# Two-layer transformer trunk: latent and neighbourhood attention, expert-choice MoE, gated embedding

A Trainium2 kernel in Tile, and a series of changes to it. Each change is traced through the code, then its result is given.

The kernel keeps the residual `x` of 512 tokens in SBUF and runs two layers over it: two attention branches, a gated output projection, a mixture of 16 experts that each take 64 tokens, and a gated per-layer embedding. TensorE does the matmuls and transposes into the PSUM pools `psA`, `psS`, `psT` and `psO`, which hold 3, 2, 2 and 1 buffers; VectorE and ScalarE empty them, and GpSimd takes some SBUF-only work. Expert weights stream in through `w_tile`, which draws on the 15 slots of `s8` and on a few early slots in pools that `ft.close()` ends. Expert 0 gathers its tokens with `pos0`, a rank counted directly from the affinities, and the other experts use `pos`. Tile derives the semaphores and slot waits from the tile accesses, and `tc.issue_after` adds issue-order edges for the weight DMAs and the warming matmuls.

## The inputs

The reference program's inputs, by name, type and shape:

~~~text
x: float32 [1, 512, 1024]
p: float32 [2, 1, 512, 256]
norm_mix: float32 [2, 1024]
w_in: float32 [2, 1024, 4256]
na_rpb: float32 [2, 8, 15, 31]
mla_q_norm: float32 [2, 384]
mla_wq_up: float32 [2, 384, 768]
mla_kv_norm: float32 [2, 256]
mla_wkv_up: float32 [2, 256, 1024]
w_na_o: float32 [2, 512, 1024]
w_mla_o: float32 [2, 512, 1024]
w_out: float32 [2, 1024, 1024]
norm_moe: float32 [2, 1024]
w_router: float32 [2, 1024, 16]
moe_w1: float32 [2, 16, 1024, 1024]
moe_w3: float32 [2, 16, 1024, 1024]
moe_w2: float32 [2, 16, 1024, 1024]
norm_ple: float32 [2, 1024]
ple_gate_w: float32 [2, 1024, 1024]
ple_w: float32 [2, 256, 1024]
norm_final: float32 [1024]
~~~

## The kernel

This version passes the check below. Parts that the changes do not touch are left out, as marked.

~~~python
from contextlib import ExitStack
import ml_dtypes
import numpy as np
import concourse.bass as bass
import concourse.tile as tile
from concourse import mybir
from concourse._compat import with_exitstack
F32 = mybir.dt.float32
F32R = mybir.dt.float32r
I32 = mybir.dt.int32
BF16 = mybir.dt.bfloat16
AF = mybir.ActivationFunctionType
ALU = mybir.AluOpType
AX = mybir.AxisListType
PSUM = bass.MemoryType.PSUM
P = 128
D = 1024
S = 512
NE = 16
CAP = 64
NEARLY = 5
ONE = 4
NA_ = 6
RING = 15
BLOCKED = 4
EARLY_END = ONE * 8 + min(ONE, BLOCKED) * 4 - 4
GATHER_B = 8
PLE_AT = 13
SPL = 3
LAST_POOL = (0, 1, 2, 3, 4, 5, 6, 7)
EF = 2
CHAIN = 17
START = 11
WARM = (16, 8)
HP = True
ON_POOL = (0, 1, 2, 3, 4, 5, 6, 7)
OHB = 3
OVER = (6, 4, 4, 4)
GATED = (3, 6)
GW, GH = 64, 8
EPS = 1e-6
WIN = ((0, 192), (64, 256), (192, 256), (320, 192))
MARGIN = (0, 64, 64, 64)
NCH = (2, 3, 3, 2)
FIRST = (0, 0, 1, 2)
BOFF = (0, 192, 192, 448)
SLOT = {(0, 0): 0, (0, 1): 1, (1, 0): 2, (1, 1): 3, (1, 2): 4, (2, 1): 5, (2, 2): 6, (2, 3): 7, (3, 2): 8, (3, 3): 9}
@with_exitstack
def trunk(ctx, tc, a, out, L=2, dbg=None):
    nc = tc.nc
    ve, sc, gp, pe = nc.vector, nc.scalar, nc.gpsimd, nc.tensor
    dma = nc.sync.dma_start
    const = ctx.enter_context(tc.tile_pool(name="const", bufs=1))
    small = ctx.enter_context(tc.tile_pool(name="small", bufs=6))
    s8 = ctx.enter_context(tc.tile_pool(name="s8", bufs=15))
    psA = ctx.enter_context(tc.tile_pool(name="psA", bufs=3, space=PSUM))
    psS = ctx.enter_context(tc.tile_pool(name="psS", bufs=2, space=PSUM))
    psT = ctx.enter_context(tc.tile_pool(name="psT", bufs=2, space=PSUM))
    psO = ctx.enter_context(tc.tile_pool(name="psO", bufs=1, space=PSUM))
    def slot(dt=F32, shape=(P, 4, S)):
        return s8.tile(list(shape), dt, tag="s8", name="s8")
    x = const.tile([P, 4, D], F32, name="x")
    def load_x(c):
        dma(x[:, c, :], a["x"][c * P:(c + 1) * P, :])
    load_x(0)
    def load(name):
        t = const.tile(list(a[name].shape), F32, name=name)
        dma(t, a[name])
        return t
    ident = load("ident")
    def acopy(o, i, scale=1.0):
        sc.activation(o, i, AF.Copy, scale=scale)
    def bc(ap, n):
        return ap.unsqueeze(2).to_broadcast([P, ap.shape[1], n])
    def rstd_of(ss, n, width, scale=1.0):
        with tc.high_priority() if HP else ExitStack():
            return rstd_of_(ss, n, width, scale)
    def rstd_of_(ss, n, width, scale):
        h = small.tile([P, n], F32, tag="rs_h", name="rs_h")
        f = -0.5 / 1.5 ** 6 / scale ** 2
        ve.tensor_scalar(h, ss, f / width, f * EPS, ALU.mult, ALU.add)
        y = small.tile([P, n], F32, tag="rs_y", name="rs_y")
        t = small.tile([P, n], F32, tag="rs_t", name="rs_t")
        a_ = small.tile([P, n], F32, tag="rs_a", name="rs_a")
        def step(t):
            if n == 1:
                ve.scalar_tensor_tensor(t, y, y, h, ALU.mult, ALU.mult)
            else:
                ve.tensor_tensor(t, y, y, ALU.mult)
                ve.tensor_tensor(t, t, h, ALU.mult)
        ve.tensor_scalar(y.bitcast(I32), h.bitcast(I32), -0.5, float(0x5F3759DF - (1 << 22) - (1 << 30)), ALU.mult, ALU.add)
        step(t)
        ve.scalar_tensor_tensor(a_, t, 5 / 3, t, ALU.add, ALU.mult)
        ve.scalar_tensor_tensor(y, a_, 1.25, y, ALU.add, ALU.mult)
        step(t)
        ve.scalar_tensor_tensor(y, t, 2 / 3, y, ALU.add, ALU.mult)
        return y
    def warm(n, after):
        if n:
            ps = psA.tile([P, S], F32, tag="A", name="warm")
            with tc.issue_after(after.ins):
                for _ in range(n):
                    pe.matmul(ps[:, 0:P], ident, x[:, 0, 0:P], start=True, stop=True)
    def split(ps, h, lo):
        acopy(h, ps)
        ve.tensor_sub(lo, ps, h.bitcast(F32))
    def mm3(ps, pairs):
        n = 3 * len(pairs)
        i = 0
        for (sh, sl), (mh, ml) in pairs:
            for s_, m_ in ((sh, mh), (sh, ml), (sl, mh)):
                pe.matmul(ps, s_, m_, start=(i == 0), stop=(i == n - 1))
                i += 1
    first = True
    for l in range(L):
        w_in = a["w_in"][l]
        wst = ExitStack()
        wp = wst.enter_context(tc.tile_pool(name=f"w{l}", bufs=3, reuse_waits="tile"))
        def load_w(src, kc, n):
            raw = wp.tile([P, kc, n], F32, tag="raw", bufs=2, name="raw")
            d = dma(raw, src.rearrange("(k p) n -> p k n", p=P))
            wh = wp.tile([P, kc, n], F32R, tag="wh", name="wh")
            wl = wp.tile([P, kc, n], F32R, tag="wl", name="wl")
            acopy(wh, raw)
            ve.tensor_sub(wl, raw, wh.bitcast(F32))
            return wh, wl, d
        hh = [slot(F32R) for _ in range(2)]
        hl = [slot(F32R) for _ in range(2)]
        hT_h = [hh[k // 4][:, k % 4, :] for k in range(8)]
        hT_l = [hl[k // 4][:, k % 4, :] for k in range(8)]
        with tc.tile_pool(name=f"n{l}", bufs=2, side="right", reuse_waits="tile") as np_:
            grow = np_.tile([P, D], F32, bufs=1, name="grow")
            dma(grow, a["g_mix"][l])
            for c in range(4):
                if first and c:
                    load_x(c)
                ss = small.tile([P, 1], F32, tag="ss", name="ss")
                xn = np_.tile([P, D], F32, tag="xn", name="xn")
# ... lines 139 to 142 left out
                for q in range(2):
                    ps = psT.tile([P, 4, P], F32, tag="T", name="tp")
# ... lines 145 to 150 left out
        def w_cols(c0, n):
            return [load_w(w_in[i * 512:(i + 1) * 512, c0:c0 + n], 4, n) for i in range(2)]
        def tok_proj(c0, n, sink):
            w = w_cols(c0, n)
            for cc in range(2):
                ps = psA.tile([P, 2, 256], F32, tag="A", name="tokp")
                for j in range(2):
                    c = 2 * cc + j
                    mm3(ps[:, j, :n], [((hT_h[k][:, c * P:(c + 1) * P], hT_l[k][:, c * P:(c + 1) * P]),
                                        (w[k // 4][0][:, k % 4, :], w[k // 4][1][:, k % 4, :])) for k in range(8)])
                sink(2 * cc, ps)
        def t_proj(c0, sink):
            w = w_cols(c0, 256)
            for j in range(2):
                ps = psA.tile([P, S], F32, tag="A", name="tp_")
                mm3(ps, [((w[k // 4][0][:, k % 4, j * P:(j + 1) * P], w[k // 4][1][:, k % 4, j * P:(j + 1) * P]),
                          (hT_h[k], hT_l[k])) for k in range(8)])
                sink(j, ps)
        lt = ExitStack()
        lp = lt.enter_context(tc.tile_pool(name=f"lat{l}", bufs=1, side="right", reuse_waits="tile"))
        lat = lp.tile([P, 4, 704], F32, name="lat")
        tq = lp.tile([P, 2, S], F32, name="tq")
# ... lines 173 to 179 left out
            def halves(j):
                for i in range(2):
                    yield 2 * j + i, slice(64 * i, 64 * i + 64), slice(64 - 64 * i, 128 - 64 * i)
            def sink_q(j, ps):
                for i, r, o in halves(j):
                    acopy(q4[r, i, :], ps[r, :], 0.125)
                    ve.scalar_tensor_tensor(q4[o, i, :], ps[r, :], 0.125, q4[r, i, :].bitcast(F32), ALU.mult, ALU.subtract)
            def sink_k(j, ps):
                for i, r, o in halves(j):
                    acopy(k4[r, i, :], ps[r, :])
                    acopy(k4[o, i, :], ps[r, :])
                    ve.tensor_sub(kl[r, j, :], ps[r, :], k4[r, i, :].bitcast(F32))
# ... lines 192 to 194 left out
        ss = small.tile([P, 8], F32, tag="ss8", name="ss8")
        for c in range(4):
            junk = lp.tile([P, 384], F32, tag="junk", bufs=2, name="junk")
            sc.activation(junk, lat[:, c, 0:384], AF.Square, accum_out=ss[:, c:c + 1])
            junk = lp.tile([P, 384], F32, tag="junk", bufs=2, name="junk")
# ... lines 200 to 202 left out
        latn = lp.tile([P, 4, 640], F32, name="latn")
        kr = lp.tile([P, 4, 4, 32], F32, name="kr")
        t0 = lp.tile([P, 4, 32], F32, name="t0")
        t1 = lp.tile([P, 4, 32], F32, name="t1")
# ... lines 207 to 216 left out
        for k in range(5):
            ps = psT.tile([P, S], F32, tag="T", name="tp")
# ... lines 219 to 223 left out
        krT = psT.tile([P, S], F32, tag="T", name="krT")
# ... lines 225 to 229 left out
        for g in range(4):
            w = load_w(a["wq_up"][l][:, g * 256:(g + 1) * 256], 3, 256)
            for j in range(2):
                ps = psA.tile([P, S], F32, tag="A", name="qup")
# ... lines 234 to 240 left out
        for g in range(2):
            w = load_w(a["wkv_up"][l][:, g * 256:(g + 1) * 256], 2, 256)
            for j in range(2):
                ps = psA.tile([P, S], F32, tag="A", name="kup")
# ... lines 245 to 249 left out
        for g in range(2):
            w = load_w(a["wkv_up"][l][:, 512 + g * 256:512 + (g + 1) * 256], 2, 256)
            for cc in range(2):
                ps = psA.tile([P, 2, 256], F32, tag="A", name="vup")
# ... lines 254 to 260 left out
        def put_y(o, yh, yl):
            acopy(yh, o)
            ve.tensor_sub(yl, o, yh.bitcast(F32))
        with tc.tile_pool(name=f"mla{l}", bufs=2, side="right", reuse_waits="tile") as ap_:
            for pr in range(4):
                for half in range(2):
                    pts = []
                    for hh_ in range(2):
                        h = 2 * pr + hh_
                        pt = ap_.tile([P, 4, 256], F32, tag="pt", bufs=4, name="pt")
                        for cc in range(2):
                            c = 2 * half + cc
                            s = psS.tile([P, S], F32, tag="S", name="s")
                            pe.matmul(s, qx[h // 4][:, h % 4, c * P:(c + 1) * P], kx[h // 4][:, h % 4, :], start=True, stop=True)
                            nm = small.tile([P, 1], F32, tag="nm", name="nm")
                            ve.tensor_reduce(nm, s, AX.X, ALU.max, negate=True)
                            sm = small.tile([P, 1], F32, tag="sm", name="sm")
                            pr_ = ap_.tile([P, S], F32, tag="p", bufs=4, name="p")
                            sc.activation(pr_, s, AF.Exp, bias=nm, accum_out=sm)
                            rs = small.tile([P, 1], F32, tag="rs", name="rs")
                            ve.reciprocal(rs, sm)
                            gp.tensor_scalar(pr_, pr_, rs, 1.0, ALU.mult, ALU.mult)
                            tp = psT.tile([P, 4, P], F32, tag="T", name="tp")
# ... lines 284 to 287 left out
                    o = psO.tile([P, 256], F32, tag="O", name="o")
# ... lines 289 to 302 left out
        mp = mt.enter_context(tc.tile_pool(name=f"m{l}", bufs=3, side="right", reuse_waits="tile"))
        with tc.tile_pool(name=f"na{l}", bufs=2, side="right", reuse_waits="tile") as ap_:
            pad = [ap_.tile([P, NCH[c] * P], F32, tag=f"pad{c}", bufs=1, name=f"pad{c}") for c in range(4)]
            for b in pad:
                gp.memset(b, 0.0)
            for pr in range(4):
                pts = []
                for hh_ in range(2):
                    h = 2 * pr + hh_
                    r = slice(hh_ * 64, hh_ * 64 + 64)
                    bias = ap_.tile([P, 640], F32, tag="bias", name="bias")
                    sc.dma_start(bias, a["bias"][l, h])
                    pt = ap_.tile([P, 10, P], F32, tag="pt", bufs=3, name="pt")
                    for c in range(4):
                        k0, kn = WIN[c]
                        s = psS.tile([P, 256], F32, tag="S", name="s")
# ... lines 319 to 322 left out
                        sb = ap_.tile([P, 256], F32, tag="sb", bufs=3, name="sb")
                        nm = small.tile([P, 1], F32, tag="nm", name="nm")
                        ve.tensor_tensor_reduce(out=sb[:, :kn], in0=s[:, :kn], in1=bias[:, BOFF[c]:BOFF[c] + kn], scale=-1.0,
                                                scalar=3.0e38, op0=ALU.add, op1=ALU.min, accum_out=nm)
                        sm = small.tile([P, 1], F32, tag="sm", name="sm")
                        sc.activation(sb[:, :kn], sb[:, :kn], AF.Exp, scale=-1.0, bias=nm, accum_out=sm)
                        rs = small.tile([P, 1], F32, tag="rs", name="rs")
# ... lines 330 to 333 left out
                        tp = psT.tile([P, 3, P], F32, tag="T", name="tp")
# ... lines 335 to 339 left out
                o = psO.tile([P, S], F32, tag="O", name="o")
# ... lines 341 to 352 left out
        for br, (g0, wo, yh, yl) in enumerate(((2240, a["w_mla_o"][l], yb_h, yb_l), (3264, a["w_na_o"][l], ya_h, ya_l))):
            for g in range(4):
                sg = []
                def gate(j, ps):
                    t = mp.tile([P, S], F32, tag="sg", name="sg")
                    sc.activation(t, ps, AF.Tanh, scale=0.5)
                    sg.append(t)
                t_proj(g0 + g * 256, gate)
                w = load_w(wo[:, g * 256:(g + 1) * 256], 4, 256)
                for j in range(2):
                    m = 2 * g + j
                    ps = psA.tile([P, S], F32, tag="A", name="op")
# ... lines 365 to 369 left out
                    else:
                        ve.scalar_tensor_tensor(sg[j], sg[j], 1.0, ps, ALU.add, ALU.mult)
                        ve.tensor_tensor(sg[j], sg[j], tbm, ALU.add)
                        mh, ml = m_h[m // 4][:, m % 4, :], m_l[m // 4][:, m % 4, :]
                        acopy(mh, sg[j])
# ... lines 375 to 377 left out
        rp = rt.enter_context(tc.tile_pool(name=f"r{l}", bufs=1, side="right", reuse_waits="tile"))
        lg = psO.tile([P, 4, NE], F32, tag="O", name="lg")
        ss = small.tile([P, 4, 4], F32, tag="ss16", name="ss16")
        gates = []
        for g in range(4):
            w = [load_w(a["w_out"][l][i * 512:(i + 1) * 512, g * 256:(g + 1) * 256], 4, 256) for i in range(2)]
            gates.append(w[1][2])
            for cc in range(2):
                ps = psA.tile([P, 2, 256], F32, tag="A", name="xo")
                for j in range(2):
                    c = 2 * cc + j
                    mm3(ps[:, j, :], [((m_h[k // 4][:, k % 4, c * P:(c + 1) * P], m_l[k // 4][:, k % 4, c * P:(c + 1) * P]),
                                       (w[k // 4][0][:, k % 4, :], w[k // 4][1][:, k % 4, :])) for k in range(8)])
                xv = x[:, 2 * cc:2 * cc + 2, g * 256:(g + 1) * 256]
                ve.scalar_tensor_tensor(xv, ps, 0.5, xv, ALU.mult, ALU.add)
                for c in (2 * cc, 2 * cc + 1):
                    junk = rp.tile([P, 256], F32, tag="junk", bufs=2, name="junk")
                    sc.activation(junk, x[:, c, g * 256:(g + 1) * 256], AF.Square, accum_out=ss[:, c, g:g + 1])
            for k in (2 * g, 2 * g + 1):
                ps = psT.tile([P, S], F32, tag="T", name="tp")
                for c in range(4):
                    pe.transpose(ps[:, c * P:(c + 1) * P], x[:, c, k * P:(k + 1) * P], ident)
                t = rp.tile([P, S], F32, tag="h2", bufs=3, name="h2")
                if k % 2:
                    sc.activation(t, ps, AF.Identity, scale=gains[:, 1, l, k:k + 1])
                else:
                    ve.tensor_scalar(t, ps, gains[:, 1, l, k:k + 1], None, ALU.mult)
                for c in range(4):
                    m_lg = pe.matmul(lg[:, c, :], t[:, c * P:(c + 1) * P], wr[:, l, k, :], start=(k == 0 and c == 0),
                              stop=(k == 7), skip_group_check=True)
        rt.close()
        wst.close()
        if dbg and l == 0:
            dma(dbg["x1"].rearrange("(c p) d -> p c d", p=P), x)
        et = ExitStack()
        ep = et.enter_context(tc.tile_pool(name=f"e{l}", bufs=2, reuse_waits="tile"))
        rt = ExitStack()
        rp = rt.enter_context(tc.tile_pool(name=f"g{l}", bufs=1, side="right", reuse_waits="tile"))
        kt = ExitStack()
        kp = kt.enter_context(tc.tile_pool(name=f"k{l}", bufs=1, side="right", reuse_waits="tile"))
        ft = ExitStack()
        fw = ft.enter_context(tc.tile_pool(name=f"f{l}", bufs=NEARLY - EF, reuse_waits="tile"))
        fw2 = ft.enter_context(tc.tile_pool(name=f"ff{l}", bufs=EF, reuse_waits="tile"))
        nw = [0, None]
        def w_tile(src):
            i = nw[0]
            nw[0] += 1
            j = (i - START) % (RING + NEARLY)
            early = j < NEARLY and START <= i < EARLY_END
            if i in (0,) + GATED:
                nw[1] = gates[1 + (i >= GATED[0]) + (i >= GATED[1])]
            t = ((fw2 if j < EF else fw) if early else s8).tile([P, 2, D], F32, tag="w" if early else "s8", name="w")
            with tc.issue_after(nw[1].ins):
                d = dma(t, src.rearrange("(k p) n -> p k n", p=P))
                if START <= i < CHAIN:
                    nw[1] = d
            return t
        before = kp.tile([P, 4, S], BF16, name="before")
        sc.dma_start(before, a["before"])
        s4_ = small.tile([P, 4], F32, tag="s4_", name="s4_")
        ve.tensor_reduce(s4_, ss, AX.X, ALU.add)
        rx = rstd_of(s4_, 4, D)
        lgs = ep.tile([P, 4, NE], F32, bufs=1, name="lgs")
        aff = ep.tile([P, 4, NE], F32, bufs=1, name="aff")
        pos = ep.tile([P, 4, NE], F32, bufs=1, name="pos")
        ve.tensor_tensor(lgs, lg, bc(rx, NE), ALU.mult)
        nm = small.tile([P, 4], F32, tag="nm4", name="nm4")
        ve.tensor_reduce(nm, lgs, AX.X, ALU.max, negate=True)
        ve.tensor_tensor(lgs, lgs, bc(nm, NE), ALU.add)
        sc.activation(lgs, lgs, AF.Exp)
        sm = small.tile([P, 4], F32, tag="sm4", name="sm4")
        ve.tensor_reduce(sm, lgs, AX.X, ALU.add)
        ve.reciprocal(sm, sm)
        ve.tensor_tensor(aff, lgs, bc(sm, NE), ALU.mult)
        warm(WARM[1], m_lg)
        rowp = []
        for _ in range(2):
            rowp.append(psT.tile([P, S], F32, tag="T", name="rowp"))
            for c in range(4):
                m = pe.matmul(rowp[-1][:, c * P:(c + 1) * P], aff[:, c, 0:1].to_broadcast([P, P]), ident, start=(c == 0), stop=(c == 3), skip_group_check=True)
        warm(WARM[0], m)
        na = small.tile([P, 4], F32, tag="nm4", name="na")
        ve.tensor_scalar(na, aff[:, :, 0], -2.0 ** 60, None, ALU.mult)
        junk = kp.tile([P, S], F32, tag="row", bufs=3, name="junk")
        junk2 = kp.tile([P, S], F32, tag="row", bufs=3, name="junk2")
        rank = small.tile([P, 2, 4], F32, tag="ss16", name="rank")
        for c in range(4):
            ve.scalar_tensor_tensor(junk, rowp[0], aff[:, c, 0:1], before[:, c, :], ALU.is_equal, ALU.mult, accum_out=rank[:, 0, c:c + 1])
            sc.activation(junk2, rowp[1], AF.Sign, scale=2.0 ** 60, bias=na[:, c:c + 1], accum_out=rank[:, 1, c:c + 1])
        pos0 = ep.tile([P, 4], F32, bufs=1, name="pos0")
        ve.tensor_scalar(pos0, rank[:, 1, :], 0.5, S / 2 + 1.0, ALU.mult, ALU.add)
        ve.tensor_tensor(pos0, pos0, rank[:, 0, :], ALU.add)
        g_moe = gains[:, 1, l, :]
        def gather_one(e):
            s0 = rp.tile([P, 4, CAP], F32, tag="s0", bufs=2, name="s0")
            for c in range(4):
                at = pos[:, c, e:e + 1] if e else pos0[:, c:c + 1]
                ve.tensor_scalar(s0[:, c, :], iota, at, rx[:, c:c + 1], ALU.is_equal, ALU.mult)
            xt = rp.tile([P, S], F32, tag="xt", name="xt")
            xg = rp.tile([P, 4, 2, CAP], F32, tag="xg0", bufs=2, name="xg0")
            g2 = g_moe.rearrange("p (h j) -> p j h", h=2)
            n = 1 if e else 2
            w = S // n
            for i in range(n):
                ps = psS.tile([P, w], F32, tag="S", name="gat")
                for c in range(4):
                    for hf in range(2):
                        pe.matmul(ps[hf * 64:(hf + 1) * 64, :], s0[:, c, :], x[:, c, hf * S + i * w:hf * S + (i + 1) * w],
                                  start=(c == 0), stop=(c == 3))
                xv = xt[:, i * w:(i + 1) * w]
# ... lines 488 to 491 left out
                ps = psT.tile([P, m, 2, CAP], F32, tag="T", name="tp")
# ... lines 493 to 497 left out
        aT = psT.tile([P, S], F32, tag="T", name="aT")
        for c in range(4):
            pe.transpose(aT[:NE, c * P:(c + 1) * P], aff[:, c, :], ident)
        def row():
            return kp.tile([NE, S], F32, tag="row", bufs=3, name="row")
        cur = row()
        ve.tensor_copy(cur.rearrange("e (r c) -> e r c", r=GH), aT[:NE, :].rearrange("e (c r) -> e r c", r=GH))
        for _ in range(CAP // 8):
            m8 = kp.tile([NE, 8], F32, tag="m8", bufs=2, name="m8")
# ... lines 507 to 517 left out
        pT = psT.tile([P, 4, NE], F32, tag="T", name="pT")
# ... lines 519 to 526 left out
        def where(pr):
            sv = qp.tile([P, 4, 2, CAP], F32, tag="oh", bufs=OHB, name="sv")
            for c in range(4):
                ve.tensor_tensor(sv[:, c], bc(pos[:, c, 2 * pr:2 * pr + 2], CAP), iota.unsqueeze(1).to_broadcast([P, 2, CAP]), ALU.is_equal)
            ps = psT.tile([P, S], F32, tag="T", name="tp")
            for c in range(4):
                pe.transpose(ps[:, c * P:(c + 1) * P], sv[:, c].rearrange("p a b -> p (a b)"), ident)
            svT = qp.tile([P, S], F32R, tag="svT", bufs=(NE - BLOCKED) // 2, name="svT")
            acopy(svT, ps)
            ps = psT.tile([P, 2], F32, tag="T", name="val")
            for c in range(4):
                pe.matmul(ps, sv[:, c].rearrange("p a b -> p (a b)"), aff[:, c, 2 * pr:2 * pr + 2], start=(c == 0), stop=(c == 3))
            val = qp.tile([P, 1], F32, tag="val", bufs=(NE - BLOCKED) // 2, name="val")
# ... lines 540 to 543 left out
        def gather(pool, e0, n):
            xg = pool.tile([P, 8, n * CAP], F32, tag="xg", bufs=1, name="xg")
            s = ga.tile([P, 4, n, CAP], F32R, tag="sel", bufs=1, name="sel")
            for c in range(4):
                ve.tensor_tensor(s[:, c], bc(pos[:, c, e0:e0 + n], CAP), iota.unsqueeze(1).to_broadcast([P, n, CAP]), ALU.is_equal)
            for k in range(8):
                xh = ga.tile([P, 4, P], F32R, tag="xh", name="xh")
                xl = ga.tile([P, 4, P], F32R, tag="xl", name="xl")
                for c in range(4):
                    xv = x[:, c, k * P:(k + 1) * P]
                    sc.activation(xh[:, c, :], xv, AF.Identity, scale=rx[:, c:c + 1])
                    ve.scalar_tensor_tensor(xl[:, c, :], xv, rx[:, c:c + 1], xh[:, c, :].bitcast(F32), ALU.mult, ALU.subtract)
                ps = psS.tile([P, n * CAP], F32, tag="S", name="gat")
                for i in range(8):
                    pe.matmul(ps, (xh if i % 2 == 0 else xl)[:, i // 2, :], s[:, i // 2].rearrange("p a b -> p (a b)"),
                              start=(i == 0), stop=(i == 7))
                if k % 2:
                    sc.activation(xg[:, k, :], ps, AF.Identity, scale=g_moe[:, k:k + 1])
                else:
                    ve.tensor_scalar(xg[:, k, :], ps, g_moe[:, k:k + 1], None, ALU.mult)
            return xg
        def hidden(e, xg, new=None):
            t13 = []
            for wsrc in (a["moe_w1"], a["moe_w3"]):
                ps = psA.tile([P, S], F32, tag="A", name="t13")
# ... lines 569 to 575 left out
            u = ep.tile([P, S], F32, tag="u", bufs=1, name="u")
# ... lines 577 to 579 left out
            tp = psT.tile([P, 4, 2, CAP], F32, tag="T", name="gT")
            for q in range(4):
                pe.transpose(tp[:, q].rearrange("p a b -> p (a b)"), u[:, q * P:(q + 1) * P], ident)
            gT = new() if new else ep.tile([P, 4, 2, CAP], F32, tag="gT", name="gT")
            acopy(gT, tp)
            return gT
        def down(e, gT, ob):
            po = psA.tile([P, S], F32, tag="A", name="po")
            for k in range(8):
                if k % 2 == 0:
                    w = w_tile(a["moe_w2"][l, e][k * P:(k + 2) * P, :])
                for hf in range(2):
                    pe.matmul(po[hf * 64:(hf + 1) * 64, :], gT[:, k % 4, k // 4, :], w[:, k % 2, hf * S:(hf + 1) * S],
                              start=(k == 0), stop=(k == 7))
            r = slice(e % 2 * 64, e % 2 * 64 + 64)
            acopy(ob[r, 0:S], po[0:64, :])
            ve.tensor_copy(ob[r, S:D], po[64:128, :])
        def scatter(pr, ob):
            svT, val = where(pr)
            for hf in range(2):
                oh = qp.tile([P, S], F32R, tag="oh", bufs=OHB, name="oh")
                ol = qp.tile([P, S], F32R, tag="oh", bufs=OHB, name="ol")
# ... lines 602 to 604 left out
                for c in range(4):
                    ps = psS.tile([P, S], F32, tag="S", name="sca")
                    pe.matmul(ps, svT[:, c * P:(c + 1) * P], oh, start=True, stop=False)
                    pe.matmul(ps, svT[:, c * P:(c + 1) * P], ol, start=False, stop=True)
                    xv = x[:, c, hf * S:(hf + 1) * S]
                    ve.tensor_tensor(xv, ps, xv, ALU.add)
        obs, products = [], []
        def outputs():
            t = s8.tile([P, 2, D], F32, tag="s8", name="ob")
            obs.extend((t[:, 0, :], t[:, 1, :]))
        room = []
        def kept():
            if not room:
                t = slot(F32, (P, 4, 4, 2, CAP))
                room.extend(t[:, i] for i in range(4))
            return room.pop(0)
        gTs, pw = [], []
        for e in range(ONE):
            gT = hidden(e, xg, kept if e >= BLOCKED else None)
            if e % 4 == 0 and e < BLOCKED:
                outputs()
            if e < ONE - 1:
                with tc.issue_after(products[-1].ins):
                    xg = gather_one(e + 1)
            else:
                ft.close()
                qt = ExitStack()
                qp = qt.enter_context(tc.tile_pool(name=f"q{l}", bufs=2, reuse_waits="tile"))
                gt = ExitStack()
                ga = gt.enter_context(tc.tile_pool(name=f"ga{l}", bufs=2, reuse_waits="tile"))
            if e < BLOCKED:
                down(e, gT, obs[e // 2])
            else:
                gTs.append(gT)
        xgA = gather(ga, ONE, NA_)
        rt.close()
        st, xt_, pt_ = ExitStack(), ExitStack(), ExitStack()
        def load_s(src, k=4):
            raw, h = slot(), slot(F32R)
            lo = slot(F32R) if k == 4 else h[:, k:2 * k, :]
            dma(raw[:, 0:k, :], src.rearrange("(k p) n -> p k n", p=P))
            for i in range(0, k, 2):
                acopy(h[:, i:i + 2, :], raw[:, i:i + 2, :])
                ve.tensor_sub(lo[:, i:i + 2, :], raw[:, i:i + 2, :], h[:, i:i + 2, :].bitcast(F32))
            return h, lo
        for e in range(ONE, NE):
            if e % 4 == 0 and e < BLOCKED:
                outputs()
            if e == GATHER_B:
                xgB = gather(xt_.enter_context(tc.tile_pool(name=f"x{l}", bufs=1, side="right", reuse_waits="tile")), ONE + NA_, NE - ONE - NA_)
            if e == ONE + NA_:
                gt.close()
                pp = pt_.enter_context(tc.tile_pool(name=f"ple{l}", bufs=2, reuse_waits="tile"))
            i = (e - ONE) % NA_
            xg = xgA if e < ONE + NA_ else xgB
            gT = hidden(e, lambda k: xg[:, k, i * CAP:(i + 1) * CAP], kept if e >= BLOCKED else None)
            if e < BLOCKED:
                down(e, gT, obs[e // 2])
            else:
                gTs.append(gT)
            if e == GATHER_B:
                for pr in range(min(e + 1, BLOCKED) // 2):
                    scatter(pr, obs[pr])
            if e % 2 and GATHER_B < e < BLOCKED:
                scatter(e // 2, obs[e // 2])
            if e == PLE_AT:
                pT_ = load_s(a["p"][l], 2)
                for hf in range(2):
                    w = load_s(a["ple_w"][l][:, hf * S:(hf + 1) * S], 2)
                    pw.append(pp.tile([P, 4, S], F32, tag="pw", name="pw"))
                    for c in range(4):
                        ps = psO.tile([P, S], F32, tag="O", name="pw")
                        cs_ = slice(c * P, (c + 1) * P)
                        mm3(ps, [((pT_[0][:, k, cs_], pT_[1][:, k, cs_]), (w[0][:, k, :], w[1][:, k, :])) for k in range(2)])
                        acopy(pw[hf][:, c, :], ps, 0.5)
        xt_.close()
        hp_ = st.enter_context(tc.tile_pool(name=f"hp{l}", bufs=16, side="right", reuse_waits="tile"))
        pairs = range(BLOCKED // 2, NE // 2)
        wheres = [where(pr) for pr in pairs]
        ss = small.tile([P, 4, 4], F32, tag="ss16", name="ss16")
        G = [slot() for _ in range(2)]
        def load_wg(q):
            raw, h, lo = slot(F32, (P, 2, D)), slot(F32R, (P, 2, D)), slot(F32R, (P, 2, D))
            dma(raw, a["ple_gate_w"][l][q * 256:(q + 1) * 256, :].rearrange("(k p) n -> p k n", p=P))
            for k in range(2):
                g = gains[:, 2, l, 2 * q + k:2 * q + k + 1]
                sc.activation(h[:, k, :], raw[:, k, :], AF.Identity, scale=g)
                ve.scalar_tensor_tensor(lo[:, k, :], raw[:, k, :], g, h[:, k, :].bitcast(F32), ALU.mult, ALU.subtract)
            return h, lo
        def product(hps, w, c, hf):
            ps = psA.tile([P, S], F32, tag="A", name="pg")
            hp, cols = hps[c], slice(hf * S, (hf + 1) * S)
            mm3(ps, [((hp[0][:, k, :], hp[1][:, k, :]), (w[0][:, k, cols], w[1][:, k, cols])) for k in range(2)])
            return ps
        todo = []
        for q in range(4):
            cols = slice(q * 256, (q + 1) * 256)
            parts = []
            for n, pr in enumerate(pairs):
                if n == len(pairs) - 2:
                    wg = load_wg(q)
                po = psA.tile([P, 256], F32, tag="A", name="po")
# ... lines 707 to 717 left out
                o = qp.tile([P, 2, 256], F32R, tag="oh", bufs=OHB, name="oh")
# ... lines 719 to 721 left out
                parts += [(sT, o[:, i, :]) for i in range(2)]
                if n % 2 == 0 and n < len(pairs) - 1:
                    continue
                for c in range(0, 4, 2):
                    ps = psS.tile([P, 2, 256], F32, tag="S", name="sca")
                    for j in range(2):
                        for i, (sT, o) in enumerate(parts):
                            pe.matmul(ps[:, j, :], sT[:, (c + j) * P:(c + j + 1) * P], o, start=(i == 0), stop=(i == len(parts) - 1))
                    ve.tensor_tensor(x[:, c:c + 2, cols], ps, x[:, c:c + 2, cols], ALU.add)
                parts = []
            for c in range(4):
                junk = pp.tile([P, S], F32, tag="spl", bufs=SPL, name="junk")
                sc.activation(junk[:, 0:256], x[:, c, cols], AF.Square, accum_out=ss[:, c, q:q + 1])
            if q == 3:
                s4_ = small.tile([P, 4], F32, tag="s4_", name="s4_")
                ve.tensor_reduce(s4_, ss, AX.X, ALU.add)
                r2 = rstd_of(s4_, 4, D, 0.5)
            hps = []
            for c in range(4):
                ps = psT.tile([P, 2, P], F32, tag="T", name="tp")
                for k in range(2):
                    pe.transpose(ps[:, k, :], x[:, c, (2 * q + k) * P:(2 * q + k + 1) * P], ident)
                hp = [hp_.tile([P, 2, P], F32R, tag="hp", name="hp") for _ in range(2)]
                split(ps, *hp)
                hps.append(hp)
            def partial(c, hf, q=q, hps=hps, wg=wg):
                ps, g = product(hps, wg, c, hf), G[hf][:, c, :]
                if q == 0:
                    acopy(g, ps)
                else:
                    ve.tensor_tensor(g, ps, g, ALU.add)
            todo = [lambda c=c, hf=hf, f=partial: f(c, hf) for hf in range(2) for c in range(4)]
        last = l == L - 1
        if last:
            gf = slot()[:, 0:2, :].rearrange("p a b -> p (a b)")
            dma(gf, a["g_final"])
        ts = [slot() for _ in range(2)]
        for c in range(4):
            for hf in range(2):
                ps = product(hps, wg, c, hf)
                t = ts[hf][:, c, :]
                ve.tensor_tensor(t, ps, G[hf][:, c, :], ALU.add)
                sc.activation(t, t, AF.Tanh, scale=r2[:, c:c + 1])
                ve.scalar_tensor_tensor(t, t, 1.0, pw[hf][:, c, :], ALU.add, ALU.mult)
                xv = x[:, c, hf * S:(hf + 1) * S]
                (gp if 2 * c + hf in (LAST_POOL if last else ON_POOL) else ve).tensor_tensor(xv, xv, t, ALU.add)
            if last:
                ss1 = small.tile([P, 1], F32, tag="ss", name="ss")
                t = slot()[:, 0:2, :].rearrange("p a b -> p (a b)")
                sc.activation(t, x[:, c, :], AF.Square, accum_out=ss1)
                r = rstd_of(ss1, 1, D)
                ve.scalar_tensor_tensor(t, x[:, c, :], r, gf, ALU.mult, ALU.mult)
                dma(out[c * P:(c + 1) * P, :], t)
        st.close()
        pt_.close()
        qt.close()
        et.close()
def _grid(a, axis):
    s = a.shape
    a = a.reshape(s[:axis] + (GH, GW) + s[axis + 1:])
    a = np.swapaxes(a, axis, axis + 1)
    return np.ascontiguousarray(a.reshape(s))
def _constants():
    f = np.float32
    t = np.arange(S)
    row, col = t % GH, t // GH
    freqs = (1.0 / (10000.0 ** (np.arange(0, 16, 2, dtype=f) / f(16)))).astype(f)
    cos, sin = [], []
    for pos in (row, col):
        ang = (pos.astype(f)[:, None] * freqs[None, :]).astype(f)
        co, si = np.cos(ang).astype(f), np.sin(ang).astype(f)
        cos += [co, co]
        sin += [-si, si]
    cos, sin = np.concatenate(cos, 1), np.concatenate(sin, 1)
    scale = f(96 ** -0.5)
    one = np.full((64, S), scale, f)
    ca, sa = (cos * scale).T.astype(f), (sin * scale).T.astype(f)
    tq = np.stack([np.concatenate([one, ca, sa]), np.concatenate([ca, sa, one])], 1)
    tk = np.stack([cos, sin], 1).reshape(4, P, 2, 32).transpose(1, 0, 2, 3)
    seq = row * GW + col
    before = ((seq[None, :] < seq[:, None]) - 0.5).astype(ml_dtypes.bfloat16)
    return {
        "before": np.ascontiguousarray(before.reshape(4, P, S).transpose(1, 0, 2)),
        "ident": np.eye(P, dtype=f),
        "tq": np.ascontiguousarray(tq),
        "tk": np.ascontiguousarray(tk),
        "iota": np.tile(np.arange(1, CAP + 1, dtype=f), (P, 1)),
    }
def _swap(w):
    s = w.shape
    return w.reshape(s[:-1] + (2, 2, 8))[..., ::-1, :].reshape(s)
def _bias_index():
    idx = np.full((P, 640), 15 * 31, np.int64)
    cq, r = np.arange(P) // GH, np.arange(P) % GH
    for c in (0, 1, 3):
# ... lines 817 to 820 left out
        start = np.clip(col - 8, 0, GW - 16)
        inside = (kc[None, :] >= start[:, None]) & (kc[None, :] < start[:, None] + 16)
        flat = (kr[None, :] - r[:, None] + 7) * 31 + (kc[None, :] - col[:, None] + 15)
        idx[:, BOFF[c]:BOFF[c] + kn] = np.where(inside, flat, 15 * 31)
    return idx
def _layout(inputs):
    i = {k: np.asarray(v) for k, v in inputs.items()}
    L = i["w_in"].shape[0]
# ... lines 829 to 832 left out
    o["gains"] = np.ascontiguousarray(g.reshape(3, L, 8, P).transpose(3, 0, 1, 2))
    lg = np.concatenate([i["mla_q_norm"], i["mla_kv_norm"]], 1)
    o["lgains"] = np.ascontiguousarray(lg.reshape(L, 5, P).transpose(2, 0, 1))
    o["g_mix"] = np.ascontiguousarray(np.broadcast_to(i["norm_mix"][:, None, :], (L, P, D)))
    o["g_final"] = np.ascontiguousarray(np.broadcast_to(i["norm_final"], (P, D)))
# ... lines 838 to 853 left out
def kernel(**inputs):
# ... lines 855 to 859 left out
    for name, v in arrays.items():
        aps[name] = nc.dram_tensor(f"in_{name}_dram", v.shape, mybir.dt.from_np(v.dtype), kind="ExternalInput").ap()
        maps[f"in_{name}_dram"] = v
    out = nc.dram_tensor("out_0_dram", (S, D), F32, kind="ExternalOutput").ap()
# ... lines 864 to 869 left out
~~~

## The check

Each version is built for the chip and then run in the instruction-level simulator with its race detector on. The run must end, and the outputs must be finite and agree with the reference within bounds. A version can fail by a data race (a PSUM bank conflict among them), a semaphore race, a deadlock, NaN or inf, wrong values, a read of memory that it has not written, or a refusal by the build. The simulator fills memory that was never written with NaN and refuses most reads of bytes that still belong to an earlier tile. Tile gives a tile its slot at its first write; tiles of one tag take their slots in the order in which the code first writes them, while other ready work may be reordered; a deadlock over slots is found when the kernel is built.

## Change 1, to the kernel above

~~~diff
--- before.py
+++ after.py
@@ -27,11 +27,10 @@
 GATHER_B = 8
 PLE_AT = 13
 SPL = 3
-LAST_POOL = (0, 1, 2, 3, 4, 5, 6, 7)
 EF = 2
-CHAIN = 17
+CHAIN = 32
 START = 11
-WARM = (16, 8)
+WARM = (3,)
 HP = True
 ON_POOL = (0, 1, 2, 3, 4, 5, 6, 7)
 OHB = 3
@@ -97,10 +96,10 @@
         return y
     def warm(n, after):
         if n:
-            ps = psA.tile([P, S], F32, tag="A", name="warm")
+            ps = psO.tile([P, S], F32, tag="O", name="warm")
             with tc.issue_after(after.ins):
                 for _ in range(n):
-                    pe.matmul(ps[:, 0:P], ident, x[:, 0, 0:P], start=True, stop=True)
+                    pe.matmul(ps, ident, x[:, 0, 0:S], start=True, stop=True)
     def split(ps, h, lo):
         acopy(h, ps)
         ve.tensor_sub(lo, ps, h.bitcast(F32))
@@ -403,7 +402,7 @@
                 else:
                     ve.tensor_scalar(t, ps, gains[:, 1, l, k:k + 1], None, ALU.mult)
                 for c in range(4):
-                    m_lg = pe.matmul(lg[:, c, :], t[:, c * P:(c + 1) * P], wr[:, l, k, :], start=(k == 0 and c == 0),
+                    pe.matmul(lg[:, c, :], t[:, c * P:(c + 1) * P], wr[:, l, k, :], start=(k == 0 and c == 0),
                               stop=(k == 7), skip_group_check=True)
         rt.close()
         wst.close()
@@ -449,7 +448,6 @@
         ve.tensor_reduce(sm, lgs, AX.X, ALU.add)
         ve.reciprocal(sm, sm)
         ve.tensor_tensor(aff, lgs, bc(sm, NE), ALU.mult)
-        warm(WARM[1], m_lg)
         rowp = []
         for _ in range(2):
             rowp.append(psT.tile([P, S], F32, tag="T", name="rowp"))
@@ -764,7 +762,7 @@
                 sc.activation(t, t, AF.Tanh, scale=r2[:, c:c + 1])
                 ve.scalar_tensor_tensor(t, t, 1.0, pw[hf][:, c, :], ALU.add, ALU.mult)
                 xv = x[:, c, hf * S:(hf + 1) * S]
-                (gp if 2 * c + hf in (LAST_POOL if last else ON_POOL) else ve).tensor_tensor(xv, xv, t, ALU.add)
+                (gp if 2 * c + hf in ON_POOL else ve).tensor_tensor(xv, xv, t, ALU.add)
             if last:
                 ss1 = small.tile([P, 1], F32, tag="ss", name="ss")
                 t = slot()[:, 0:2, :].rearrange("p a b -> p (a b)")
~~~

The change replaces the two `warm` calls by one of three 512-column matmuls into a `psO` tile, raises `CHAIN` to 32, and uses `ON_POOL` in both layers. Two things are to be checked: whether each DMA chained in `w_tile` up to index 31 can get its `s8` or `w` slot without waiting on later work, and whether `lg` is fully read before `warm` writes the single `O` slot.

`CHAIN = 32` makes DMAs 11 to 31 each store themselves in `nw[1]`, so 12 to 31 each follow the DMA one index earlier and all from 32 on follow 31. Indices 11 and 12 take the two `fw2` slots, 13 to 15 the three `fw` slots, 16 to 30 `s8`, and 31 reuses the `fw2` slot of 11. `down` reads each weight tile right after its `w_tile` call, and `hidden` returns only `gT`. One `ob` slot out of 15 outlives its expert here. Every slot wait and every chain edge therefore points to earlier code, so no circle can close.

`lg` is read by `ve.tensor_tensor(lgs, lg, bc(rx, NE), ALU.mult)`. That result leads to `aff`, then to `m`, which `warm` must follow, and the single `O` slot passes on only after that read. The 512 fp32 columns fill one 2 KiB bank, the limit stated in the Trainium skill's page "PSUM — Partial Sum Buffer". Nothing reads the warm tile, and the next printed `O` tile is `pw` at expert 13. `ON_POOL` covers all of 0 to 7, and no use of `m_lg` or `LAST_POOL` remains.

Verdict: it passes the check.

Result: the version passed the check.

## Change 2, to the kernel above

~~~diff
--- before.py
+++ after.py
@@ -416,21 +416,16 @@
         kt = ExitStack()
         kp = kt.enter_context(tc.tile_pool(name=f"k{l}", bufs=1, side="right", reuse_waits="tile"))
         ft = ExitStack()
-        fw = ft.enter_context(tc.tile_pool(name=f"f{l}", bufs=NEARLY - EF, reuse_waits="tile"))
-        fw2 = ft.enter_context(tc.tile_pool(name=f"ff{l}", bufs=EF, reuse_waits="tile"))
-        nw = [0, None]
+        fw = ft.enter_context(tc.tile_pool(name=f"f{l}", bufs=NEARLY, reuse_waits="tile"))
+        nw = [0]
         def w_tile(src):
             i = nw[0]
             nw[0] += 1
-            j = (i - START) % (RING + NEARLY)
-            early = j < NEARLY and START <= i < EARLY_END
-            if i in (0,) + GATED:
-                nw[1] = gates[1 + (i >= GATED[0]) + (i >= GATED[1])]
-            t = ((fw2 if j < EF else fw) if early else s8).tile([P, 2, D], F32, tag="w" if early else "s8", name="w")
-            with tc.issue_after(nw[1].ins):
-                d = dma(t, src.rearrange("(k p) n -> p k n", p=P))
-                if START <= i < CHAIN:
-                    nw[1] = d
+            early = (i - 12) % (RING + NEARLY) < NEARLY and 12 <= i < EARLY_END
+            gate_dma = gates[1 + (i >= GATED[0]) + (i >= GATED[1])]
+            t = (fw if early else s8).tile([P, 2, D], F32, tag="w" if early else "s8", name="w")
+            with tc.issue_after(gate_dma.ins):
+                dma(t, src.rearrange("(k p) n -> p k n", p=P))
             return t
         before = kp.tile([P, 4, S], BF16, name="before")
         sc.dma_start(before, a["before"])
~~~

The change merges `fw2` into one `fw` pool of `NEARLY` buffers, starts early tiles at index 12, and orders every weight DMA only after an entry of `gates`. Two things are to be checked: whether the unchained DMAs of `w_tile` can always obtain their `s8` and `fw` slots without a circular wait, and whether every `fw` tile is requested and used before `ft.close()`.

`gates` receives one DMA per `g in range(4)`, so `gates[1 + (i >= GATED[0]) + (i >= GATED[1])]` reads entries 1, 2 and 3, all issued by earlier code. The `s8` weight tiles are 0 to 11, 17 to 31 and 37 onward. `down` reads each tile right after its call, and `hidden` returns only `gT`. Of 15 slots, `ob` holds one until `scatter`, and `kept` later takes three for twelve experts. The `fw` tiles are 12 to 16 and then 32 to 36, five for five slots, so 32 waits only for readers of 12. A DMA of 12 may pass that of 11, but they use separate pools and each reader waits for its own tile. Slot waits point only to earlier code, so none is circular.

`EARLY_END` is 32 + 16 - 4 = 44, counting eight tiles per `hidden` and four per `down`. Indices 32 to 35 thus belong to `down` of expert 2 and 36 to `hidden` of expert 3. `ft.close()` follows that `hidden`, and all indices from 44 on fail `i < EARLY_END`. Five buffers also occupy the bytes that three plus two did.

Verdict: it passes the check.

Result: the version passed the check.

## Change 3, on top of change 1

~~~diff
--- before.py
+++ after.py
@@ -749,6 +749,11 @@
                 else:
                     ve.tensor_tensor(g, ps, g, ALU.add)
             todo = [lambda c=c, hf=hf, f=partial: f(c, hf) for hf in range(2) for c in range(4)]
+        s4_ = small.tile([P, 4], F32, tag="s4_", name="s4_")
+        ve.tensor_reduce(s4_, ss, AX.X, ALU.add)
+        r = rstd_of(s4_, 4, D)
+        r2 = small.tile([P, 4], F32, tag="s4_", name="s4_")
+        ve.tensor_scalar(r2, r, 0.5, None, ALU.mult)
         last = l == L - 1
         if last:
             gf = slot()[:, 0:2, :].rearrange("p a b -> p (a b)")
@@ -762,7 +767,7 @@
                 sc.activation(t, t, AF.Tanh, scale=r2[:, c:c + 1])
                 ve.scalar_tensor_tensor(t, t, 1.0, pw[hf][:, c, :], ALU.add, ALU.mult)
                 xv = x[:, c, hf * S:(hf + 1) * S]
-                (gp if 2 * c + hf in ON_POOL else ve).tensor_tensor(xv, xv, t, ALU.add)
+                gp.tensor_tensor(xv, xv, t, ALU.add)
             if last:
                 ss1 = small.tile([P, 1], F32, tag="ss", name="ss")
                 t = slot()[:, 0:2, :].rearrange("p a b -> p (a b)")
@@ -797,7 +802,7 @@
     tq = np.stack([np.concatenate([one, ca, sa]), np.concatenate([ca, sa, one])], 1)
     tk = np.stack([cos, sin], 1).reshape(4, P, 2, 32).transpose(1, 0, 2, 3)
     seq = row * GW + col
-    before = ((seq[None, :] < seq[:, None]) - 0.5).astype(ml_dtypes.bfloat16)
+    before = (seq[None, :] < seq[:, None]).astype(ml_dtypes.bfloat16)
     return {
         "before": np.ascontiguousarray(before.reshape(4, P, S).transpose(1, 0, 2)),
         "ident": np.eye(P, dtype=f),
~~~

The change recomputes `r2` after the `q` loop as half of a new `rstd_of` result, issues all final additions on `gp`, and drops the 0.5 subtracted in `before`. Two things are to be checked: whether `pos0` still equals an integer rank that `iota` can match, and whether the new `r2` holds half the reciprocal root in a `s4_` slot that stays valid through the Tanh calls.

`rank[:, 1, c]` sums Sign over 512 columns: G larger affinities minus the smaller ones. With E equal columns, the token itself included, `0.5` times that plus 257 is G + 1 + E/2. `rank[:, 0, c]` adds the sum of `before` over those E columns. In the version it starts from, that sum is T - E/2, where T counts equal tokens with smaller `seq`, so `pos0` is G + 1 + T. The new `before` adds only T, and E/2 stays.

A token with a unique affinity has E = 1 and T = 0, so its `pos0` is G + 1.5. `iota` holds the integers 1 to 64, so `ALU.is_equal` in `gather_one` leaves that token's row of `s0` zero, even for the best token. The `gat` matmuls for expert 0 therefore miss the tokens it should take.

`rstd_of` divides by `scale ** 2` under the root, so half of `r` equals the old `r2` up to rounding. Its `s4_` tile is one of six and is held until the Tanh calls have read it. `ON_POOL` already covered 0 to 7. The lost input of expert 0 makes `x`, and so `out`, wrong.

Verdict: it gives wrong values.

Result: the version gave wrong values.

~~~text
output 0 (1, 512, 1024): relative error 4.422e-01 (under 2e-2 is asked for); farthest at (0, 445, 733): -551.9462280273438 for 447.9186706542969
~~~
